# A change to a kernel

A Trainium2 kernel in Tile. Each change is traced through the code before it is run; then its result is given, and at the end why.

## The inputs

From the reference program:

~~~python
D_MODEL = 1024
BATCH = 1
SEQ = 256
DEPTH = 2
N_EVEN = (DEPTH + 1) // 2
N_ODD = DEPTH // 2
NORM_EPS = 1e-6
F32 = jnp.float32
GLA_HEADS = 4
GLA_DK = D_MODEL // 16
GLA_DV = D_MODEL // 8
GLA_RANK = 16
GLA_TAU = 16.0
GLA_CHUNK = 64
GLA_SIZES = (GLA_HEADS * GLA_DK, GLA_HEADS * GLA_DK, GLA_HEADS * GLA_DV, GLA_HEADS * GLA_DV, GLA_RANK)
GLA_COLS = 2 * GLA_HEADS * GLA_DK + 2 * GLA_HEADS * GLA_DV + GLA_RANK
RWKV_HEADS = 8
RWKV_N = 64
RWKV_WIDTH = RWKV_HEADS * RWKV_N
RWKV_LORA_W = 64
RWKV_LORA_A = 64
RWKV_LORA_G = 128
RWKV_CHUNK = 16
RWKV_DECAY_SCALE = 0.6065306597126334
RWKV_GN_EPS = RWKV_N * 1e-5
RWKV_L2_EPS = 1e-12
RWKV_SIZES = (RWKV_WIDTH, RWKV_LORA_W, RWKV_WIDTH, RWKV_WIDTH, RWKV_LORA_A, RWKV_LORA_G)
RWKV_COLS = 3 * RWKV_WIDTH + RWKV_LORA_W + RWKV_LORA_A + RWKV_LORA_G
AB_COLS = GLA_COLS + RWKV_COLS
LRU_WIDTH = D_MODEL // 2
LRU_BLOCKS = 4
LRU_BLOCK = LRU_WIDTH // LRU_BLOCKS
LRU_C = 8.0
LRU_CONV = 4
MLSTM_HEADS = 4
MLSTM_CONV = 4
def setup_inputs(seed=0):
    out = dict(first_inputs(seed))
    for name, value in second_inputs(seed + 1).items():
        if name != "x":
            out[name + "_2"] = value
    return out
def setup_inputs(seed=0):
    import zlib
    import numpy as np
    out = dict(_drawn_inputs(seed))
    spreads = {}
    factors = {'mem_norm_g': 4.593,
     'rwkv_k_k': 8.0,
     'rwkv_ln_g': 2.947,
     'lru_gate_b': 8.0,
     'mlstm_norm_g': 3.288,
     'norm_xattn_g': 5.324,
     'hgrn_lb_2': 3.476,
     'hgrn_norm_w_2': 3.215,
     'g_post_ffn_2': 3.926,
     'b_gu_2': 8.0,
     'b_down_2': 8.0}
    for name, (base, spread) in spreads.items():
        noise = np.random.default_rng([zlib.crc32(name.encode()), seed]).standard_normal(out[name].shape)
        drawn = base * np.exp(spread * noise) if base else spread * noise
        out[name] = jnp.asarray(drawn.astype(out[name].dtype))
    for name, factor in factors.items():
        out[name] = (out[name] * factor).astype(out[name].dtype)
    return out
~~~

## The kernel

This version passes the check below. Parts that the changes do not touch are left out, as marked.

~~~python
import math
from contextlib import ExitStack
import numpy as np
import concourse.bass as bass
import concourse.tile as tile
from concourse import mybir
F32 = mybir.dt.float32
F32R = mybir.dt.float32r
BF16 = mybir.dt.bfloat16
I32 = mybir.dt.int32
AF = mybir.ActivationFunctionType
OP = mybir.AluOpType
# ... lines 13 to 29 left out
SPL = 2
GA, GN = 2, 2
WARM = {
    "lt1": 4,
    "lg1": 14,
    "y": 14,
}
LAG = 2
MJ = 3
RK, BP = (0, 5)
RINGB = 6
KVB = 8
BLKB = 24
ORDER = (("small", 4), ("lp", 1), ("cp", 1), ("hlp", 3), ("hbp", 10), ("rawp", 5))
RKN = [(1, 0), (1, 2)]
SGB, SLB = 2, 2
WH = 1
KQ = 2
XR = "sv"
HP = {}
LRUP = "034"
MO = 0
TO = 0
# ... lines 53 to 58 stand in the diff
PRE = (0, 0, 2, 2, 3, 3)
D = 1024
T = 256
DFF = 2752
NFB = 22
NE = 32
RW = 1552
EPS = 1e-6
NEG = -1e30
def _cols(v):
    v = np.asarray(v).reshape(-1)
    n = -(-v.size // 128)
    out = np.zeros((n * 128,), v.dtype)
    out[: v.size] = v
    return out.reshape(n, 128).T
def _pvec(I):
    mu = I["rwkv_mu"][0]
    parts = []
    def add(name, arr):
        parts.append((name, arr))
    for l in range(2):
        add(f"g_mix{l}", _cols(I["norm_mix_g"][l]))
        add(f"g_xa{l}", _cols(I["norm_xattn_g"][l]))
# ... lines 82 to 165 left out
def _consts0():
# ... lines 167 to 169 left out
    return _pack([
        ("ident", (p == q).astype(f)),
# ... lines 172 to 182 left out
    q = np.arange(96) % 32
    cap = np.where(q < 2, 64, np.where(q < 17, 96, 32))
    row = lambda a: np.broadcast_to(a[None, :], (128, 96)).astype(f)
    return _pack([
        ("rid", row(q)),
        ("off", row(cap + 64 * (np.arange(96) // 32))),
        ("iota16", np.broadcast_to(np.arange(16)[None, :], (128, 16)).astype(f)),
    ])
def _pack(parts):
    off, o = {}, 0
    for n, a in parts:
        off[n] = (o, a.shape[1])
        o += a.shape[1]
    return np.ascontiguousarray(np.concatenate([a for _, a in parts], 1)), off
class Net:
    def __init__(self, tc, ctx, dr, offs):
        self.tc, self.ctx, self.dr, self.nc = tc, ctx, dr, tc.nc
        self.offs = offs
        self.queue, self.loads, self.after, self.ahead = {}, [], None, None
        self.nada = 0
        nc = self.nc
        ec = ctx.enter_context
# ... lines 205 to 211 stand in the diff
        self.half = self.kp.tile([128, 16], F32, name="mhalf")
        nc.gpsimd.memset(self.half, -0.5)
        self.h = self.load_rows(self.dr["x"][0], "h", keep=True)
        self.c0 = self.kp.tile([128, self.dr["consts0"].shape[1]], F32, name="c0")
        nc.sync.dma_start(self.c0, self.dr["consts0"])
        self.ident = self.C0("ident")
        self.ones = self.C0("ones")
    def C0(self, name):
        o, w = self.offs["consts0"][name]
        return self.c0[:, o:o + w]
    def router_w(self):
        nc = self.nc
        self.wr = self.lp.tile([128, 8, NE], F32, name="wr")
        nc.sync.dma_start(self.wr, self.dr["w_router_2"][0].rearrange("(k p) e -> p k e", p=128))
        self.br = self.lp.tile([128, NE], F32, name="br")
        row = self.cp.tile([1, NE], F32, name="brow")
        nc.sync.dma_start(row, self.dr["b_router_2"][0:1, :])
        ps = self.ps("rb")
        for k in range(8):
            self.mm(ps[0:1, 0:NE], self.modc[:, 2, k:k + 1], self.wr[:, k, :], start=(k == 0), stop=(k == 7))
        nc.vector.tensor_tensor(row, ps[0:1, 0:NE], row, op=OP.add)
        ps = self.ps("rb")
# ... lines 234 to 236 left out
    def open1(self, ctx):
        tc, ec = self.tc, ctx.enter_context
        self.psum = ec(tc.tile_pool(name="psum", bufs=8, space=bass.MemoryType.PSUM))
        self.nd = 4
        for n, k in ORDER:
            setattr(self, n, ec(tc.tile_pool(name=n, bufs=k)))
# ... lines 243 to 262 left out
    def blk(self, name, dt=F32):
        self.n += 1
        return self.blkp.tile([128, 1024], dt, tag="blk", name=f"B{name}_{self.n}")
    def ps(self, name="ps"):
        self.n += 1
        dense = name in ("pj", "vps", "mk", "mvp", "qp", "ug", "tm", "ada", "as", "accd", "mc", "bc", "rb", "wm")
        return self.psum.tile([128, 512], F32, tag="pd" if dense and self.nd else "ps",
                              bufs=self.nd if dense and self.nd else 8 - self.nd, name=f"{name}_{self.n}")
# ... lines 271 to 273 left out
    def warm(self, point):
# ... lines 275 to 277 left out
        last = next(i for i in reversed(self.nc.cur_bb.bb.instructions) if i.engine == mybir.EngineType.PE)
        a = self.ident.bitcast(BF16)
        ps = self.ps("wm")
        with self.tc.issue_after(last):
# ... lines 282 to 301 left out
    def sm(self, name, w, dt=F32, bufs=None):
# ... lines 303 to 306 left out
        kw = {} if bufs is None else {"bufs": bufs}
# ... lines 308 to 310 left out
    def wunit(self, pieces, zero=None, tile=None, rows=128):
# ... lines 312 to 321 left out
        with ExitStack() as c:
            if self.after:
                self.after[0] -= 1
                if self.after[0] < 0:
                    for i in self.after[1]:
                        c.enter_context(self.tc.issue_after(i.ins))
# ... lines 328 to 372 left out
    def token_row(self, cols, name):
        ps = self.ps("tr")
        for tt in range(2):
            self.mm(ps[:, 128 * tt:128 * tt + 128], cols[tt].to_broadcast([128, 128]), self.ident)
# ... lines 377 to 401 left out
    def scaled_T(self, xr, g):
        nc = self.nc
        xh, xl = self.new_xT("x")
        for k2 in range(4):
            ps = self.ps("tr").rearrange("p (k t) -> p k t", k=2)
            for kk, tt in (((0, 0), (0, 1), (1, 0), (1, 1)), ((0, 0), (1, 0), (0, 1), (1, 1)))[TO]:
                k = 2 * k2 + kk
                nc.tensor.transpose(ps[:, kk, tt * 128:tt * 128 + 128], xr[tt][:, k * 128:k * 128 + 128], self.ident)
# ... lines 410 to 431 left out
    def mixer0(self, xT, memkv):
# ... lines 433 to 505 left out
        c2 = -0.5 * 0.6065306597126334
        nc.vector.tensor_scalar(lw, lw, c2, c2, op0=OP.mult, op1=OP.add)
# ... lines 508 to 566 left out
        def to_tm(src, dst, eng):
            for tt in range(2):
                ps = self.ps("tt")
                for j in range(4):
                    nc.tensor.transpose(ps[:, j * 128:j * 128 + 128], src(j, tt), self.ident)
# ... lines 572 to 594 left out
        AB = [self.sm("AB", 512, bufs=2) for _ in range(2)]
# ... lines 596 to 632 left out
        tmp = self.sm("rwt", 64, bufs=2)
# ... lines 634 to 642 left out
        for dst, pat in ((X, "p l j -> p j l"), (XT, "p l j -> p l j")):
            B = self.sm("B", 512)
# ... lines 645 to 654 left out
        Y = [self.sm("Y", 512, bufs=2) for _ in range(2)]
# ... lines 656 to 659 left out
                py = h8(self.ps("py"))
# ... lines 661 to 723 left out
            py = h8(self.ps("py"))
# ... lines 725 to 755 left out
        for j2 in range(2):
            ps = self.ps("yt").rearrange("p (k t) -> p k t", k=2)
            for jj in range(2):
                j = 2 * j2 + jj
                for tt in range(2):
                    nc.tensor.transpose(ps[:, jj, ts(tt)], yn[tt][:, j * 128:j * 128 + 128], self.ident)
# ... lines 762 to 775 left out
    def gla_tiles(self):
        self.n += 1
        return [self.fb(n) for n in ("qk", "sg", "V")] + [self.small.tile([128, 256], F32, tag="alr", bufs=1, name=f"alr_{self.n}")]
# ... lines 779 to 809 left out
    def gla(self, tiles, al2, mh, ml):
# ... lines 811 to 848 left out
        for tt in range(2):
            for j in range(2):
                nc.tensor.transpose(ps[:, (2 * tt + j) * 128:(2 * tt + j) * 128 + 128], b2(kef)[:, j, tt * 128:tt * 128 + 128], self.ident)
# ... lines 852 to 866 left out
        S = [None] + [self.sm("gS", 256, bufs=3).rearrange("p (b e) -> p b e", b=2) for _ in range(3)]
# ... lines 868 to 878 left out
        on = [q4(self.sm("gon", 512)) for _ in range(2)]
# ... lines 880 to 894 left out
        for j2 in range(2):
            ps = b2(self.ps("gt"))
            for jj in range(2):
                j = 2 * j2 + jj
                for tt in range(2):
                    nc.tensor.transpose(ps[:, jj, tt * 128:tt * 128 + 128], on[j % 2][:, j // 2, tt, :], self.ident)
# ... lines 901 to 936 left out
    def xattn(self, h, l, kv):
# ... lines 938 to 952 left out
        for h2 in range(2):
# ... lines 954 to 960 left out
            for hh in range(2):
                hd = 2 * h2 + hh
                pt = self.ps("pt").rearrange("p (k t) -> p k t", k=2)
                for kt in range(2):
                    for tt in range(2):
                        nc.tensor.transpose(pt[:, kt, tt * 128:tt * 128 + 128], P[tt][:, hd, kt * 128:kt * 128 + 128], self.ident)
                PT = self.sm("PT", 512).rearrange("p (k t) -> p k t", k=2)
                nc.vector.tensor_copy(PT, pt)
# ... lines 969 to 988 left out
    def ffn(self, h, l, aside=None):
# ... lines 990 to 993 left out
        Wu, Wd = self.dr["ffn_w_up"][l], self.dr["ffn_w_down"][l]
# ... lines 995 to 1019 left out
        def down_unit(j):
            n = min(128, DFF - 128 * j)
            return self.wunit([(lambda r: r[0:n], Wd[128 * j:128 * j + n, :])], rows=n)
# ... lines 1023 to 1027 left out
        held, acts = [], {}
        for n in range(NFB + LAG):
            if n < NFB:
                acts[JO[n]] = up(JO[n])
            if aside and n == MJ:
                aside()
            if n >= LAG:
                i = JO[n - LAG]
                unit = down_unit(i)
                if n - LAG < NFB - TAIL:
                    for tt in range(2):
                        down(i, acts[i], unit, tt)
                else:
                    held.append((i, acts[i], unit))
# ... lines 1042 to 1045 left out
    def mixer1(self, xT):
# ... lines 1047 to 1126 left out
        for tt in range(2):
            nc.tensor.transpose(pq[:, tt, :], qn[:, tt * 128:tt * 128 + 128], self.ident)
# ... lines 1129 to 1131 left out
        nc.vector.tensor_tensor(dg, ch[:, 5, :].unsqueeze(2).to_broadcast([4, 4, 4]),
                                self.ident[0:4, 0:4].unsqueeze(1).to_broadcast([4, 4, 4]), op=OP.mult)
# ... lines 1134 to 1143 left out
        for j2 in range(2):
            pq_, pk_ = b2(self.ps("q_")), b2(self.ps("k_"))
            pe = b2(self.ps("se"))
            for jj in range(2):
# ... lines 1148 to 1150 left out
                self.mm(pe[:, jj, :], self.ident[0:4, j:j + 1].to_broadcast([4, 128]), fx)
# ... lines 1152 to 1176 left out
        for j in range(4):
            self.mm(pr_[j // 2][:, j % 2, :], self.ident[0:4, j:j + 1].to_broadcast([4, 128]), tmp)
# ... lines 1179 to 1229 left out
        for j2 in range(2):
            ps = b2(self.ps("ht"))
            for jj in range(2):
                j = 2 * j2 + jj
                for tt in range(2):
                    nc.tensor.transpose(ps[:, jj, tt * 128:tt * 128 + 128], h4(hn[tt])[:, j, :], self.ident)
# ... lines 1236 to 1296 left out
    def row_bc(self, src, t):
        self.nc.sync.dma_start(t, bass.AP(tensor=src.tensor, offset=src.offset, ap=[[0, 128], [1, D]]))
# ... lines 1299 to 1327 left out
    def mod_cols(self, mrow, rows):
        nc = self.nc
        mc = self.modc
        for r, parts in rows:
            pc = self.ps("mc").rearrange("p (i c) -> p i c", i=4)
            for i in range(4):
                nc.tensor.transpose(pc[:, i, :], mrow[r][:, 128 * i:128 * i + 128], self.ident)
# ... lines 1335 to 1385 left out
        self.after = [GA, (i, j), GN]
        return sq, s1
    def mod_T(self, xr, sc, sh):
        nc = self.nc
        xh, xl = self.new_xT("x")
        for k2 in range(4):
            ps = self.ps("tr").rearrange("p (k t) -> p k t", k=2)
            t = self.sm("mt", 512).rearrange("p (k t) -> p k t", k=2)
            for kk in range(2):
                k = 2 * k2 + kk
                for tt in range(2):
                    nc.tensor.transpose(ps[:, kk, tt * 128:tt * 128 + 128], xr[tt][:, k * 128:k * 128 + 128], self.ident)
# ... lines 1398 to 1403 left out
        self.last = i
        return xh, xl
    def flip(self, t, x):
        nc = self.nc
        for k2 in range(2):
            ps = self.ps("tr").rearrange("p (k t) -> p k t", k=4)
            for kk in range(4):
                k = 4 * k2 + kk
                nc.tensor.transpose(ps[:, kk, :], x[:, 128 * k:128 * k + 128], self.ident)
# ... lines 1413 to 1417 left out
    def mixer2(self, xT, mrow):
# ... lines 1419 to 1478 left out
        for tt in range(2):
            pa, pk = h4(self.ps("pa")), h4(self.ps("pk"))
            a, kt = h4(self.sm("aT", 512)), h4(self.sm("kt", 512))
            for j in range(4):
                self.mm(pa[:, j, :], b3(ke)[:, j, ts(tt)], b3(q)[:, j, ts(tt)])
                nc.tensor.transpose(pk[:, j, :], b3(kd)[:, j, ts(tt)], self.ident)
# ... lines 1485 to 1500 left out
        on = [self.sm("on", 512) for _ in range(2)]
# ... lines 1502 to 1525 left out
        def attend(tt, par, i0, ni):
# ... lines 1527 to 1539 left out
            pt = self.ps("apt").rearrange("p (a t) -> p a t", a=4)
            for i in range(ni):
                for kt in range(nk):
                    nc.tensor.transpose(pt[:, nk * i + kt, :], S[:, i, kt * 128:kt * 128 + 128], self.ident)
            PT = self.sm("aPT", 512).rearrange("p (a t) -> p a t", a=4)
            nc.vector.tensor_copy(PT, pt)
# ... lines 1546 to 1569 left out
        for j2 in range(2):
            ps = b2(self.ps("ot"))
            for jj in range(2):
                j = 2 * j2 + jj
                for tt in range(2):
                    nc.tensor.transpose(ps[:, jj, ts(tt)], h4(on[tt])[:, j, :], self.ident)
# ... lines 1576 to 1579 left out
        for j2 in range(2):
            ps = b2(self.ps("at"))
            for jj in range(2):
                j = 2 * j2 + jj
                for tt in range(2):
                    nc.tensor.transpose(ps[:, jj, ts(tt)], oa[tt][:, j * 128:j * 128 + 128], self.ident)
# ... lines 1586 to 1588 left out
    def preload(self, n):
        Wg = self.dr["w_gu_2"][0]
        for i in range(len(self.pre), min(len(self.pre) + n, NPRE)):
            self.pre.append(self.ring(Wg[i % 2, 128 * (i // 2):128 * (i // 2) + 128, :]))
# ... lines 1593 to 1601 left out
        held = []
# ... lines 1603 to 1614 left out
    def gated_add(self, x, y, gate):
# ... lines 1616 to 1636 left out
        self.id4 = self.small.tile([128, NE], F32, name="id4", bufs=1)
# ... lines 1638 to 1651 left out
        for tt in range(2):
# ... lines 1653 to 1657 left out
            lT = self.small.tile([128, 128], F32, tag="lT", name=f"lT{tt}", bufs=2)
# ... lines 1659 to 1663 left out
    def second_mix(self, x, normed, mrow):
# ... lines 1665 to 1668 left out
        with self.tc.issue_after(self.last.ins):
# ... lines 1670 to 1673 left out
        mT = self.mixer2(xT, mrow)
        y = self.dense_tm(self.dr["w_out_2"][0], mT, (4, 5, 6, 7, 0, 1, 2, 3), BK[3], self.fb)
        self.gated_add(x, y, self.gate_m)
    def C2(self, name):
        o, w = self.offs["consts2"][name]
        return self.ct2[:, o:o + w]
    def open2(self, ctx):
        tc, ec = self.tc, ctx.enter_context
        self.psum = ec(tc.tile_pool(name="psum2", bufs=8, space=bass.MemoryType.PSUM, reuse_waits="tile"))
        self.nd = 0
        self.mp = ec(tc.tile_pool(name="mp", bufs=1, reuse_waits="tile"))
        self.m2 = ec(tc.tile_pool(name="m2", bufs=2, reuse_waits="tile"))
        self.ringp = [ec(tc.tile_pool(name=f"ringp{i}", bufs=1, reuse_waits="tile")) for i in range(RINGB)]
        self.nring8 = 0
        nc = self.nc
        self.acc = [self.mt(f"acc{tt}", [128, D]) for tt in range(2)]
        self.xg = self.mt("xg", [128, 8, 128])
    def mt(self, name, shape, dt=F32):
        return self.mp.tile(shape, dt, name=name)
    def ya(self):
        return self.mt2("ya", [128, D], bufs=1)
    def mt2(self, name, shape, dt=F32, bufs=None):
# ... lines 1696 to 1707 stand in the diff
        for h, t in enumerate(ts):
            self.ring_half(t, src, h)
        return lambda c, n=512: ts[c // 1024][:, c % 1024:c % 1024 + n]
    def ring_half(self, t, src, h):
        if len(src.shape) == 2:
            s = src[:, 1024 * h:1024 * h + 1024]
        else:
            a = src.shape[1] // 2
            s, t = src[:, a * h:a * h + a, :], t.rearrange("p (a c) -> p a c", a=a)
        self.last_ring = self.nc.sync.dma_start(t, s)
    def ring8(self, src):
# ... lines 1719 to 1724 stand in the diff
            tile = self.ring_kind()
            if tile:
                ts.append([tile("ring") for _ in range(2)])
            else:
                t = self.ringt()
                ts.append([t[:, 0:1024], t[:, 1024:2048]])
        for h in range(2):
            for t, src in zip(ts, srcs):
                self.ring_half(t[h], src, h)
# ... lines 1734 to 1741 stand in the diff
        self.x = x
        self.gate = self.mt("gate", [128, 2, NE])
        mask = self.mt("mask", [128, 2, NE])
        self.posm = self.mt("posm", [128, 2, NE])
        lgs = []
        for tt in range(2):
            lg = self.lg[:, tt, :]
            mx = self.mt2("mx", [128, 8])
            nc.vector.max(mx, lg)
            gt, eq, cs = self.mt2("gw", [128, 192])[:, 0:3 * NE].rearrange("p (a e) -> a p e", a=3)
            cnt = self.mt2("cnt", [128, 1])
            nc.vector.tensor_scalar(gt, lg, mx[:, 3:4], 0.0, op0=OP.is_gt, op1=OP.add, accum_out=cnt)
            nc.vector.tensor_scalar(eq, lg, mx[:, 3:4], None, op0=OP.is_equal)
            nc.vector.tensor_tensor_scan(cs, self.ones[:, 0:NE], eq, 0.0, op0=OP.mult, op1=OP.add)
            nc.vector.tensor_scalar(cnt, cnt, -1.0, 4.0, op0=OP.mult, op1=OP.add)
            nc.vector.scalar_tensor_tensor(eq, cs, cnt, eq, op0=OP.is_le, op1=OP.mult)
            nc.vector.tensor_tensor(mask[:, tt, :], gt, eq, op=OP.add)
            lgs.append((lg, mx))
        ones, before = self.ones, self.C0("before")
        for tt in range(2):
            pp = self.ps("pp")
            if tt == 1:
# ... lines 1764 to 1792 left out
    def later(self):
        c = ExitStack()
        for i in self.mark + [self.last_ring]:
            c.enter_context(self.tc.issue_after(i.ins))
        return c
    def bias_parts(self):
# ... lines 1799 to 1801 left out
        for hf in range(2):
# ... lines 1803 to 1806 left out
            t = self.mt2("sg", [128, 512], bufs=SGB).bitcast(BF16)
# ... lines 1808 to 1826 left out
    def transposed(self, a):
        pg = self.ps("gT")
        for tt in range(2):
            self.nc.tensor.transpose(pg[0:NE, tt * 128:tt * 128 + 128], a[:, tt, :], self.ident)
# ... lines 1831 to 1841 left out
        pr, pc = self.ps("cr"), self.ps("cc")
        for tt in range(2):
            self.mm(pr[r, 0:NE], self.ones[:, r], mask[:, tt, :], start=(tt == 0), stop=(tt == 1))
            counted = self.mm(pc[r, 0:1], m3[:, tt, :], self.ones[:, 0:1], start=(tt == 0), stop=(tt == 1))
        nc.vector.tensor_copy(self.cnt, pc[r, 0:1])
        kr, kc, rk = self.mt("kr", [96, NE]), self.mt("kc", [96, 1]), self.mt("rkc", [96, 1])
        nc.vector.scalar_tensor_tensor(kr, pr[r, 0:NE], 32.0, self.C0("tie_r")[r], op0=OP.mult, op1=OP.add)
        nc.vector.scalar_tensor_tensor(kc, self.cnt, 32.0, self.C0("tie_c")[r], op0=OP.mult, op1=OP.add)
        nc.vector.tensor_scalar(kr, kr, kc, 0.0, op0=OP.is_gt, op1=OP.add, accum_out=rk)
        self.perm = self.mt("perm", [96, NE])
        nc.vector.tensor_scalar(self.perm, self.C0("iota")[r, 0:NE], rk, None, op0=OP.is_equal)
        self.sel3p = self.mt("sel3p", [128, NE], BF16)
        nc.vector.tensor_copy(self.sel3p[r], self.perm)
        pe = self.ps("er")
        ordered = self.mm(pe[:, 0:NE], self.C0("pid32")[0:NE].to_broadcast([NE, 128]), self.perm[0:NE])
        self.erow = self.mt("erow", [128, NE])
        nc.vector.tensor_copy(self.erow, pe[:, 0:NE])
        self.eidx = self.mt("eidx", [128, NE], I32)
        return [counted, ordered, nc.vector.tensor_copy(self.eidx, self.erow)]
    def permute(self, gT):
        self.gatep, self.posp = self.mt("gatep", [128, 2, NE]), self.mt("posp", [128, 2, NE])
        for t, dst in ((gT, self.gatep), (self.transposed(self.posm), self.posp)):
            for tt in range(2):
# ... lines 1865 to 1871 stand in the diff
        xg, pre = self.xg, self.pre
        def selection(pos, es, caps):
            offs = (0, caps[0])
            Dm = self.mt2("sl", [128, 512], bufs=SLB)[:, 0:256].rearrange("p (t s) -> p t s", t=2)
            for tt in range(2):
                for i in range(2):
                    nc.vector.tensor_scalar(Dm[:, tt, offs[i]:offs[i] + caps[i]], slot[:, 0:caps[i]], pos[:, tt, es[i]:es[i] + 1],
                                            self.rs[:, tt:tt + 1], op0=OP.is_equal, op1=OP.mult)
            return Dm
        def dispatch(Dm, first=False):
            nb = 4 if first else 2
            w = 8 // nb
            dps = [self.ps("dx").rearrange("p (k t) -> p k t", k=4) for _ in range(nb)]
            for db, tt in [(db, tt) for tt in range(2) for db in range(8)] if first else [(db, tt) for db in range(8) for tt in range(2)]:
                self.mm(dps[db // w][:, db % w, :], self.x[tt][:, db * 128:db * 128 + 128], Dm[:, tt, :],
                        start=(tt == 0 and (not first or db % w == 0)), stop=(tt == 1))
                if db % w == w - 1 and tt == 1:
                    self.modulate(xg, dps[db // w], db // w, w)
        pending = None
        for pair in range(NE // 2):
            first, last = pair == 0, pair == NE // 2 - 1
            if first:
                gate, pos = self.gate, self.posm
                es, caps = (0, 1), (64, 64)
                parts = ((0, 64, 0), (64, 64, 1))
                e = es
            else:
                gate, pos = self.gatep, self.posp
                es, caps = (1 + pair, NE - pair), (96, 32)
                parts = ((0, 32, 0), (32, 32, 0), (64, 32, 0), (96, 32, 1))
# ... lines 1902 to 1921 stand in the diff
            for k in range(8):
                with ExitStack() as c:
                    if first:
                        c.enter_context(self.tc.issue_after(self.loads[-1].ins))
                        if k == 0:
                            c.enter_context(self.tc.high_priority(offset=0))
                    w = [pre.pop(0) if pre else self.ring(wg(i, k)) for i in range(2)]
                for n in range(4):
                    for o, m, i in parts:
                        with ExitStack() as c:
                            for r, kn in enumerate(RKN):
                                if first and (k, n) >= kn:
                                    c.enter_context(self.tc.issue_after(ranked[r].ins))
                            self.mm(pg[n][o:o + m], xg[:, k, o:o + m], w[i](512 * n), start=(k == 0), stop=False)
                if k == CB and pending:
                    pending()
                if first and k == RK:
                    with self.later():
                        ranked = self.rank()
                if first and k == BP:
                    with self.later(), self.tc.issue_after(ranked[2].ins):
# ... lines 1943 to 1953 stand in the diff
                for i in range(2):
                    q = slice(es[i], es[i] + 1)
                    with self.later():
                        nc.vector.tensor_scalar(gw[:, offs[i]:offs[i] + caps[i]], slot[:, 0:caps[i]], pos[:, tt, q], gate[:, tt, q], op0=OP.is_equal, op1=OP.mult)
                with self.tc.issue_after(biased.ins):
                    nc.tensor.transpose(pgt[:, tt * 128:tt * 128 + 128], gw, self.ident)
            if last:
                GT = self.mt2("GT", [128, T])
                nc.scalar.copy(GT, pgt[:, 0:T])
                self.pa = [self.ps("cb")[:, 0:256] for _ in range(2)]
                for tt in range(2):
                    self.mm(self.pa[tt], self.ident, self.acc[tt][:, 768:1024], stop=False)
                self.warm("last")
            else:
                GT, gs = self.mt2("GT", [128, T], F32R), self.mt2("gs", [128, 1])
                nc.vector.tensor_scalar(GT, pgt[:, 0:T], 0.0, None, op0=OP.is_gt)
                nc.scalar.activation(self.mt2("gw", [128, 192]).bitcast(BF16)[:, 0:T], pgt[:, 0:T], AF.Identity, accum_out=gs)
                with self.later():
                    Dm = selection(self.posp, (2 + pair, NE - 1 - pair), (96, 32))
            acts = [self.swiglu(pg[n], pg[n + 2]) for n in range(2)]
            if not last:
                with self.tc.issue_after(biased.ins):
                    dispatch(Dm)
            aT = self.ya().rearrange("p (k s) -> p k s", k=8)
# ... lines 1978 to 1984 stand in the diff
                self.last_down(ws, aT, parts, GT)
                break
            pd = [self.ps("dn") for _ in range(2)]
            ws = [[self.ring(wd(i, u)) for i in range(2)] for u in range(4)]
            for u, w in enumerate(ws):
                for a in range(2):
                    k = 2 * u + a
                    for n in range(2):
                        for o, m, i in parts:
                            c0 = a * 1024 + 512 * n
                            self.mm(pd[n][o:o + m], aT[:, k, o:o + m], w[i](c0), start=(k == 0), stop=(k == 7))
            if pair == 6:
                self.overflow_table()
            elif pair == 8:
                self.overflow_slots()
            yh, yl = self.mt2("ya", [128, D], F32R, bufs=1), []
            for n in range(2):
                h, t = yh[:, 512 * n:512 * n + 512], self.mt2("sl", [128, 512], F32R, bufs=SLB)
                nc.scalar.mul(h, pd[n], gs)
                nc.vector.scalar_tensor_tensor(t, pd[n], gs, h.bitcast(F32), op0=OP.mult, op1=OP.subtract)
                yl.append(t)
            def pending(GT=GT, yh=yh, yl=yl):
                for n in range(2):
                    s = slice(512 * n, 512 * n + 512)
                    for tt in range(2):
                        p = self.ps("cb")
                        g = GT[:, tt * 128:tt * 128 + 128]
                        self.mm(p, g, yh[:, s], stop=False)
                        self.mm(p, g, yl[n], start=False)
# ... lines 2014 to 2021 stand in the diff
            s, w = cols[u], cols[u].stop - cols[u].start
            pd = self.ps("dn")
            for k in range(8):
                for o, m, i in parts:
                    v = ws[k // 4][i](512 * (k % 4), w) if u == 0 else ws[u + 1][i](256 * k, w)
                    self.mm(pd[o:o + m, 0:w], aT[:, k, o:o + m], v, start=(k == 0), stop=(k == 7))
            nc.vector.tensor_copy(y[:, s], pd[:, 0:w])
        def combine(u):
            s, w = cols[u], cols[u].stop - cols[u].start
            pa = [self.ps("cb")[:, 0:w] for _ in range(2)] if u < 2 else self.pa
            for tt in range(2):
                self.mm(pa[tt], GT[:, tt * 128:tt * 128 + 128], y[:, s], start=(u < 2))
            for tt in range(2):
                if u < 2:
                    nc.vector.tensor_tensor(self.acc[tt][:, s], pa[tt], self.acc[tt][:, s], op=OP.add)
                self.gated(tt, u, s, self.acc[tt][:, s] if u < 2 else pa[tt])
        down(0)
        down(1)
        combine(0)
        down(2)
        combine(1)
        combine(2)
# ... lines 2044 to 2046 left out
    def gated(self, tt, u, s, a):
        junk = self.mt2("sg", [128, 512], bufs=SGB).bitcast(BF16)
        self.nc.scalar.activation(junk[:, s], a, AF.Square, accum_out=self.ss[:, tt, u:u + 1])
        self.nc.vector.tensor_tensor(self.t[tt][:, s], a, self.gate_f[:, s], op=OP.mult)
# ... lines 2051 to 2064 left out
    def swiglu(self, pglu, plin):
        nc = self.nc
        g, l = self.mt2("sg", [128, 512], bufs=SGB), self.mt2("sl", [128, 512], bufs=SLB)
# ... lines 2068 to 2072 left out
    def overflow_table(self):
# ... lines 2074 to 2080 left out
        fl, rk, e3 = self.mt2("sl", [128, 512], bufs=SLB)[0:32, 0:288].rearrange("p (x e) -> x p e", x=3)
# ... lines 2082 to 2089 left out
        oh, t2 = (self.mt2("sg", [128, 512], bufs=SGB).bitcast(BF16)[0:32, 0:768].rearrange("p (a b) -> p a b", a=8) for _ in range(2))
# ... lines 2091 to 2100 left out
        self.ovsel = sel = self.mt("ovsel", [32, 16])
        nc.vector.tensor_scalar(sel, eb[:, 2, :], self.C0("pid32")[0:32], None, op0=OP.is_equal)
        nc.vector.tensor_scalar(eb[:, 1, :], eb[:, 1, :], -1.0, None, op0=OP.mult)
        self.oveb = eb
    def overflow_slots(self):
        nc, sel, eb = self.nc, self.ovsel, self.oveb
        self.ovp = self.mt("ovp", [128, 2, 16])
        self.ovg = self.mt("ovg", [128, 2, 16])
        pTs = self.transposed(self.posp)
        for tt in range(2):
            p = self.ps("op")
            self.mm(p[:, 0:16], pTs[0:NE, tt * 128:tt * 128 + 128], sel, stop=False)
            self.mm(p[:, 0:16], self.ones[0:1, :], eb[0:1, 1, :], start=False)
            nc.scalar.copy(self.ovp[:, tt, :], p[:, 0:16])
        gTs = self.transposed(self.gatep)
        for tt in range(2):
            p = self.ps("og")
            self.mm(p[:, 0:16], gTs[0:NE, tt * 128:tt * 128 + 128], sel)
            nc.scalar.copy(self.ovg[:, tt, :], p[:, 0:16])
    def overflow(self):
        nc, tc = self.nc, self.tc
        Wg, Wd = self.dr["w_gu_2"][0], self.dr["w_down_2"][0]
# ... lines 2123 to 2128 stand in the diff
            for tt in range(2):
                nc.scalar.copy(pc[:, tt:tt + 1], self.ovp[:, tt, bass.ds(i, 1)])
                nc.scalar.copy(pc[:, 2 + tt:3 + tt], self.ovg[:, tt, bass.ds(i, 1)])
            dm = self.mt2("gw", [128, 192])[:, 0:128].rearrange("p (a s) -> p a s", a=2)
            gw = self.mt2("GT", [128, T]).rearrange("p (t a s) -> p t a s", t=2, a=2)
            for tt in range(2):
                nc.vector.tensor_scalar(dm[:, tt, :], self.C0("iota")[:, 1:65], pc[:, tt:tt + 1], self.rs[:, tt:tt + 1], op0=OP.is_equal, op1=OP.mult)
                nc.vector.tensor_scalar(gw[:, tt], self.C0("iota")[:, 1:65].unsqueeze(1).to_broadcast([128, 2, 64]),
                                        pc[:, tt:tt + 1], pc[:, 2 + tt:3 + tt], op0=OP.is_equal, op1=OP.mult)
            px = self.ps("ox").rearrange("p (k s) -> p k s", k=8)
            for k in range(8):
                for tt in range(2):
                    self.mm(px[:, k, :], self.x[tt][:, 128 * k:128 * k + 128], dm[:, tt, :], start=(tt == 0), stop=(tt == 1))
            xo = self.mt2("sl", [128, 512], bufs=SLB).rearrange("p (k s) -> p k s", k=8)
            bc = lambda n: self.modc[:, n, :].unsqueeze(2).to_broadcast([128, 8, 64])
            nc.vector.tensor_tensor(xo, px, bc(3), op=OP.mult)
            nc.vector.tensor_tensor(xo, xo, bc(2), op=OP.add)
            pg = [self.ps("og") for _ in range(2)]
            for k in range(8):
                for x in range(2):
                    for hf in range(2):
                        c0 = x * 1024 + hf * 512
                        self.mm(pg[x][64 * hf:64 * hf + 64], xo[:, k, :], wg[k](c0), start=(k == 0), stop=False)
            bsel = self.mt2("obs", [128, 2], BF16)
            ef = self.mt2("oef", [128, 1])
            pe = self.ps("oe")
            nc.scalar.copy(ef[0:1], self.ovid0[0:1, bass.ds(i, 1)])
            self.mm(pe[:, 0:2], self.ones[0:1, :], ef[0:1, 0:1].to_broadcast([1, 2]))
            nc.vector.tensor_scalar(bsel, pe[:, 0:2], self.C0("pid32"), None, op0=OP.is_equal)
            for x in range(2):
                for hf in range(2):
                    c0 = x * 1024 + hf * 512
                    self.mm(pg[x][64 * hf:64 * hf + 64], bsel[0:96, 0:1].to_broadcast([96, 64]), self.b3[0:96, c0:c0 + 512], start=False)
            act = self.swiglu(pg[0], pg[1])
            pt = self.ps("oat").rearrange("p (f s) -> p f s", f=4)
            for f in range(4):
# ... lines 2165 to 2171 stand in the diff
                    c0 = (k % 2) * 1024 + hf * 512
                    self.mm(pd[64 * hf:64 * hf + 64], aT[:, k % 4, k // 4, :], wd[k // 2](c0), start=(k == 0), stop=(k == 7))
            y = self.ya()[:, 0:512]
            nc.vector.tensor_copy(y, pd)
            pgt = self.ps("ogt")
            for tt in range(2):
                nc.tensor.transpose(pgt[:, tt * 128:tt * 128 + 128], gw[:, tt].rearrange("p a s -> p (a s)"), self.ident)
            GT = self.mt2("GT", [128, T])
            nc.scalar.copy(GT, pgt[:, 0:T])
            for tt in range(2):
                for hf in range(2):
                    s = slice(512 * hf, 512 * hf + 512)
                    p = self.ps("ocb")
                    self.mm(p, GT[64 * hf:64 * hf + 64, tt * 128:tt * 128 + 128], y[64 * hf:64 * hf + 64, :])
                    nc.vector.tensor_tensor(self.acc[tt][:, s], p, self.acc[tt][:, s], op=OP.add)
            for u, s in enumerate((slice(0, 512), slice(512, 768), slice(768, 1024))):
                for tt in range(2):
# ... lines 2189 to 2195 stand in the diff
                self.mm(p[:, 128 * k:128 * k + 128], self.modc[:, 4, 4 * u + k:4 * u + k + 1].to_broadcast([128, 128]), self.ident)
            self.nc.scalar.copy(self.gate_f[:, 512 * u:512 * u + 512], p)
def body(tc, dr, offs, out):
    with ExitStack() as ctx:
        net = Net(tc, ctx, dr, offs)
        net.keep(ctx)
        with ExitStack() as c1:
            net.open1(c1)
            h = net.h
            xT = net.norm_T(h, net.V("g_mix0"))
            def memory():
                if WH >= 1:
                    net.nc.sync.dma_start(net.ct, dr["consts"])
                mem = net.load_rows(dr["mem"][0], "mem")
                return net.norm_T(mem, net.V("g_mem"))
            if WH < 2:
                memT = memory()
            kv = [net.kv_tiles() for _ in range(2)]
            mrow = [t[:, s:s + 512] for t in (net.blk("mrow") for _ in range(2)) for s in (0, 512)]
            for r in range(4):
                net.nc.gpsimd.memset(mrow[r], float(r == 3))
            net.modc = net.kp.tile([128, 5, 8], F32, name="modc")
            net.queue = {"a": net.ada(mrow)}
            def memkv():
                m = memory() if WH >= 2 else memT
                net.queue["k0"], net.queue["k1"] = (net.mem_kv(m, l, kv[l]) for l in range(2))
            if WH < 2:
                memkv()
            for l in range(2):
                if l == 1:
                    xT = net.norm_T(h, net.V("g_mix1"))
                    net.fill("n1")
                mT = net.mixer0(xT, memkv) if l == 0 else net.mixer1(xT)
                net.residual_tm(h, dr["w_mix_out"][l], mT, (4, 5, 6, 7, 0, 1, 2, 3) if l == 0 or not MO else range(8), BK[l])
                net.xattn(h, l, kv[l])
                net.ffn(h, l, (lambda: net.mod_first(mrow)) if l else None)
            xr = net.final_norm(h)
            net.second_mix(h, xr, mrow)
        with ExitStack() as c2:
# ... lines 2235 to 2241 stand in the diff
           "w_router_2", "b_router_2", "w_gu_2", "b_gu_2", "w_down_2", "b_down_2"]
def arrange(inputs):
    I = {n: np.ascontiguousarray(a) for n, a in inputs.items()}
    arrays = {n: I[n] for n in _DIRECT}
    offs = {}
    arrays["pvec"], offs["pvec"] = _pvec(I)
    arrays["wsmall"], offs["wsmall"] = _wsmall(I)
    arrays["wsmall1"] = _wsmall1(I)
    arrays["consts"], offs["consts"] = _consts()
    arrays["consts0"], offs["consts0"] = _consts0()
    arrays["consts2"], offs["consts2"] = _consts2()
    return arrays, offs
def kernel(**inputs):
    import concourse.bacc as bacc
    from concourse.bass_utils import run_bass_kernel_spmd
    arrays, offs = arrange(inputs)
    nc = bacc.Bacc("TRN2", target_bir_lowering=False, num_devices=1, dynamic_dma_scratch_size=1024)
    dr = {n: nc.dram_tensor(f"in_{n}_dram", a.shape, mybir.dt.from_np(a.dtype), kind="ExternalInput").ap()
          for n, a in arrays.items()}
    out = nc.dram_tensor("out_0_dram", (1, T, D), F32, kind="ExternalOutput").ap()
    with tile.TileContext(nc, schedule_with_timeline_sim=True) as tc:
        body(tc, dr, offs, out[0])
    r = run_bass_kernel_spmd(nc, [{f"in_{n}_dram": a for n, a in arrays.items()}], core_ids=[0])
    return r.results[0]["out_0_dram"]
~~~

## The check

Each version is built for the chip and then run in the instruction-level simulator with its race detector on. The run must end, and the outputs must be finite and agree with the reference within bounds. A version can fail by a data race, a semaphore race, a deadlock, NaN or inf, wrong values, a read of memory that it has not written, or a refusal by the build. The simulator fills memory that was never written with NaN and refuses most reads of bytes that still belong to an earlier tile. Tile gives a tile its slot at its first write; tiles of one tag take their slots in the order in which the code first writes them, while other ready work may be reordered; a deadlock over slots is found when the kernel is built. The race detector takes semaphore waits and drains, with what follows from them, as order. Queue order serves between TensorE's matmuls and transposes, except in the row-tile case below; on another engine it does not order a compute instruction's write after an earlier compute instruction's read, whatever the distance. It also counts as data races, when nothing orders them, two engines on one PSUM bank and 32-partition quadrant, reads included; two matmuls from different row tiles of one tiling mode into one bank and quadrant; and two Pool instructions in which different Q7 cores both read or both write the same 16 partitions, the cores being counted from each operand's start partition. A wait on an engine's compute instruction covers its earlier compute instructions. Most reads of SBUF or PSUM bytes last written under another tensor's name are refused, padding included.

## Change 1, to the kernel above

~~~diff
--- before.py
+++ after.py
@@ -53,6 +53,7 @@
 GP = 1
 CB = 1
 RORD = (2, 1, 5, 4, 3, 0)
+QORD = tuple(range(12))
 SEQ = "k" * 1 + "b" * 12 + "r" * 5 + "k" * 3 + "r" * 1
 JO = list(range(15))+[21]+list(range(15,21))
 NPRE = 13
@@ -205,7 +206,9 @@
         self.n = 0
     def keep(self, ctx):
         self.kp = ctx.enter_context(self.tc.tile_pool(name="keepp", bufs=1))
-        self.blkp = ctx.enter_context(self.tc.tile_pool(name="blkp", bufs=BLKB, reuse_waits="tile"))
+        self.blkc = ExitStack()
+        self.blkp = self.blkc.enter_context(self.tc.tile_pool(name="blkp", bufs=BLKB, side="right", reuse_waits="tile"))
+        self.ringq = None
         self.kvp = ctx.enter_context(self.tc.tile_pool(name="kvp", bufs=KVB, reuse_waits="tile"))
         self.nring, self.pre = 0, []
         nc = self.nc
@@ -1696,12 +1699,18 @@
         self.n += 1
         kw = {} if bufs is None else {"bufs": bufs}
         return self.m2.tile(shape, dt, tag=name, name=f"{name}_{self.n}", **kw)
+    def widen(self, ctx):
+        self.blkc.close()
+        self.ringq = [ctx.enter_context(self.tc.tile_pool(name=f"ringq{i}", bufs=1, side="right", reuse_waits="tile")) for i in range(BLKB // 2)]
+        self.nringq = 0
     def ring(self, src):
         tile = self.ring_kind()
         return self.ring44(src, tile) if tile else self.ring8(src)
     def ring_kind(self):
         kind = SEQ[self.nring % len(SEQ)]
         self.nring += 1
+        if kind == "b" and self.ringq:
+            return None
         return {"r": None, "b": self.blk, "k": self.fb}[kind]
     def ring44(self, src, tile):
         ts = [tile("ring") for _ in range(2)]
@@ -1719,6 +1728,12 @@
         t = self.ringt()
         self.last_ring = self.nc.sync.dma_start(t if len(src.shape) == 2 else t.rearrange("p (a c) -> p a c", a=src.shape[1]), src)
         return lambda c, n=512: t[:, c:c + n]
+    def spare(self):
+        p = self.ringq[QORD[self.nringq % len(QORD)]]
+        self.nringq += 1
+        self.n += 1
+        t = p.tile([128, 2048], F32, tag="ring", name=f"spare_{self.n}")
+        return t[:, 0:1024], t[:, 1024:2048]
     def ring_pair(self, srcs):
         ts = []
         for _ in srcs:
@@ -1734,8 +1749,12 @@
         return [lambda c, n=512, t=t: t[c // 1024][:, c % 1024:c % 1024 + n] for t in ts]
     def ringt(self):
         self.n += 1
-        p = self.ringp[RORD[self.nring8 % RINGB]]
-        self.nring8 += 1
+        if SEQ[(self.nring - 1) % len(SEQ)] == "b":
+            p = self.ringq[QORD[self.nringq % len(QORD)]]
+            self.nringq += 1
+        else:
+            p = self.ringp[RORD[self.nring8 % RINGB]]
+            self.nring8 += 1
         return p.tile([128, 2048], F32, tag="ring", name=f"ring_{self.n}")
     def route(self, x):
         nc = self.nc
@@ -1865,7 +1884,7 @@
                 p = self.ps("pm")
                 self.mm(p[:, 0:NE], t[0:NE, tt * 128:tt * 128 + 128], self.perm[0:NE])
                 self.nc.scalar.copy(dst[:, tt, :], p[:, 0:NE])
-    def moe(self):
+    def moe(self, rings):
         nc = self.nc
         slot = self.C0("iota")[:, 1:97]
         Wg, Wd = self.dr["w_gu_2"][0], self.dr["w_down_2"][0]
@@ -1902,20 +1921,18 @@
                 with self.tc.issue_after(self.last_ring.ins):
                     e = [nc.values_load(self.eidx[0:1, q:q + 1], engines=(mybir.EngineType.SP,), min_val=0, max_val=NE - 1) for q in es]
             offs = (0, caps[0])
-            if last:
-                self.gate_row()
             def wg(i, k):
                 if first:
                     return Wg[e[i], 128 * k:128 * k + 128, :]
                 return Wg[bass.ds(e[i], 1), 128 * k:128 * k + 128, :].rearrange("a p c -> (a p) c")
             def wd(i, u):
                 if first:
-                    return Wd[e[i], 256 * u:256 * u + 256, :].rearrange("(a p) c -> p a c", p=128)
+                    return Wd[e[i], 256 * u:256 * u + 256, :].rearrange("(p a) c -> p a c", p=128)
                 if last and u < 2:
                     return Wd[bass.ds(e[i], 1), 512 * u:512 * u + 512, 0:512].rearrange("b (a p) c -> p (b a) c", p=128)
                 if last:
                     return Wd[bass.ds(e[i], 1), :, 256 * u:256 * u + 256].rearrange("b (a p) c -> p (b a) c", p=128)
-                return Wd[bass.ds(e[i], 1), 256 * u:256 * u + 256, :].rearrange("b (a p) c -> p (b a) c", p=128)
+                return Wd[bass.ds(e[i], 1), 256 * u:256 * u + 256, :].rearrange("b (p a) c -> p (b a) c", p=128)
             if first:
                 dispatch(selection(pos, es, caps), True)
             pg = [self.ps("gu") for _ in range(4)]
@@ -1943,11 +1960,15 @@
                         self.gates()
                         self.bias_parts()
                         self.permute(self.start_acc())
+            if first:
+                self.widen(rings)
             sel = self.sel3 if first else self.sel3p
             for n in range(4):
                 for o, m, i in parts:
                     biased = self.mm(pg[n][o:o + m], sel[0:96, es[i]:es[i] + 1].to_broadcast([96, m]),
                                      self.b3[0:96, 512 * n:512 * n + 512], start=False)
+            if last:
+                self.gate_row()
             pgt = self.ps("gw")
             for tt in range(2):
                 gw = self.mt2("gw", [128, 192])[:, 0:128]
@@ -1978,7 +1999,8 @@
             for n in range(2):
                 pt = self.ps("at").rearrange("p (f s) -> p f s", f=4)
                 for f in range(4):
-                    nc.tensor.transpose(pt[:, f, :], acts[n][:, 128 * f:128 * f + 128], self.ident)
+                    a = acts[n][:, 128 * f:128 * f + 128] if last else acts[n].rearrange("p (u q a) -> p u a q", u=2, a=2)[:, f // 2, f % 2, :]
+                    nc.tensor.transpose(pt[:, f, :], a, self.ident)
                 nc.scalar.mul(aT[:, 4 * n:4 * n + 4, :], pt, 1.0 / 1.702)
             if last:
                 ws = [self.ring_pair([wd(i, u) for i in range(2)]) for u in range(4)]
@@ -2014,8 +2036,8 @@
                         nc.vector.tensor_tensor(self.acc[tt][:, s], p, self.acc[tt][:, s], op=OP.add)
     def last_down(self, ws, aT, parts, GT):
         nc = self.nc
-        y = self.blk("y")
-        self.t = [self.xg.rearrange("p k s -> p (k s)"), self.blk("t")]
+        y, t = self.spare()
+        self.t = [self.xg.rearrange("p k s -> p (k s)"), t]
         self.ss = self.mt("fss", [128, 2, 3])
         cols = (slice(0, 512), slice(512, 768), slice(768, 1024))
         def down(u):
@@ -2123,6 +2145,7 @@
         n = nc.values_load(self.cidx[0:1, 16:17], min_val=0, max_val=15)
         with tc.For_i(0, n, 1) as i:
             e = nc.values_load(self.cidx[0:1, bass.ds(i, 1)], engines=(mybir.EngineType.SP,), min_val=0, max_val=NE - 1)
+            self.nring = SEQ.index("r") + 1
             w44 = lambda s: self.ring44(s, self.fb)
             wg = [(self.ring8 if k < 4 else w44)(Wg[bass.ds(e, 1), 128 * k:128 * k + 128, :].rearrange("a p c -> (a p) c")) for k in range(8)]
             pc = self.mt2("opc", [128, 4])
@@ -2165,7 +2188,7 @@
                 nc.tensor.transpose(pt[:, f, :], act[:, 128 * f:128 * f + 128], self.ident)
             aT = self.ya()[:, 0:512].rearrange("p (f h s) -> p f h s", f=4, h=2)
             nc.scalar.mul(aT.rearrange("p f h s -> p f (h s)"), pt, 1.0 / 1.702)
-            wd = [self.ring44(Wd[bass.ds(e, 1), 256 * u:256 * u + 256, :].rearrange("b (a p) c -> p (b a) c", p=128), self.blk) for u in range(4)]
+            wd = [self.ring8(Wd[bass.ds(e, 1), 256 * u:256 * u + 256, :].rearrange("b (a p) c -> p (b a) c", p=128)) for u in range(4)]
             pd = self.ps("od")
             for k in range(8):
                 for hf in range(2):
@@ -2189,7 +2212,7 @@
                     self.gated(tt, u, s, self.acc[tt][:, s])
             self.result()
     def gate_row(self):
-        self.gate_f = self.blk("gate_f")
+        self.gate_f = self.spare()[0]
         for u in range(2):
             p = self.ps("gf")
             for k in range(4):
@@ -2235,7 +2258,7 @@
             net.out = out
             net.open2(c2)
             net.route(h)
-            net.moe()
+            net.moe(c2)
             net.overflow()
 _DIRECT = ["x", "mem", "ab_w_in", "cd_w_in", "w_mix_out", "xattn_wq", "xattn_wkv", "xattn_wo", "ffn_w_up", "ffn_w_down",
            "final_norm_g", "w_ada_2", "b_ada_2", "g_post_mix_2", "w_in_2", "w_out_2", "g_pre_ffn_2", "g_post_ffn_2",
~~~

### Trace

1. The hunks, in order.
- Constants: `QORD = tuple(range(12))`.
- `keep`: `blkp` (24 x 4 KiB per partition) moves to `side="right"`, under its own `blkc`; `ringq = None`.
- `widen`: closes `blkp` and opens 12 single-slot pools `ringq{i}`. `ring_kind` returns None for "b" once they exist.
- `spare`: one [128, 2048] tile from `ringq`, returned as two halves.
- `ringt`: picks `ringq` or `ringp` by the kind.
- `moe(rings)`: `gate_row` moves behind the bias matmuls; `wd` uses `(p a)` except in the last pair; `widen` runs in pair 0.
- Transposes of `acts`: a step-2 view, except in the last pair.
- `last_down`: `y` and `t` come from one spare.
- `overflow`: sets `nring`; its `wd` uses `ring8`. `gate_row` uses a spare. `body` passes `c2`.

2. Space. `blkp` took 24 x 1024 x 4 = 98304 bytes. `ringq` takes 12 x 2048 x 4 = 98304 bytes, and the two are never open together. There is no growth. Right-side nesting: the printed pools of `open2` name no side, and `open1`'s pools are closed by then, so `blkp` is alone on the right when `blkc.close()` runs. `kvp` and `keepp` lie on the other side. `ringq` is entered on `c2`, which closes before `ctx`.

3. Which blk tiles are live at `widen`? SEQ has 1+12+5+3+1 = 22 entries: index 0 k, 1 to 12 b, 13 to 17 r, 18 to 20 k, 21 r. `PRE` sums to 10, so the preloads take indices 0 to 9; with indices 10 to 12, loaded in pair 0, 12 b units take 24 blk tiles. Pair 0 wants 16 `wg` units: 10 preloaded, then indices 10 to 15, b at 10 to 12 and r at 13 to 15. Units 1 to 12 are read at k = 0 to 6, before `widen`. Could another value, such as `self.x`, `self.lg` or `self.b3`, still live in a blk slot? `h` is loaded with `keep=True`, which speaks against it. The allocations of `lg` and `b3` are left out, so this closes only on the printed lines.

4. First use of `ringq`. Pair 0's `wd` units have nring 16 to 23: r, r, k, k, k, r, k, b. Only the last reaches `ringq[0]`. Its bytes likely last held pair 0 `wg` weights, whose readers are pair 0 matmuls, traced earlier. The DMA must wait for them; Tile derives that wait from the tile releases, as it did when `open1`'s pools gave way to `open2`'s. These matmuls need nothing from that DMA, so there is no cycle. `ring8` writes the whole tile in one DMA under its new name before any read.

5. Is `ringt` right about kind before `widen`? `ring_kind` increments first, so `SEQ[(self.nring - 1) % len(SEQ)]` is the current unit's kind. Before `widen`, "b" returns `self.blk` and never reaches `ringt`. No access to `ringq = None` arises.

6. Could a long-held spare block a weight load? Before the last pair 15 x 24 = 360 units have gone, and 360 mod 22 = 8. The last pair's `wg` takes indices 8 to 21, 0, 1: b at 8 to 12 and at 1, six units. Then `gate_row` takes position g. `ws` takes indices 2 to 9, eight b units, positions g+1 to g+8. `last_down` takes g+9 once, since `y, t` are halves of one tile. That is 10 positions of 12, so no load lands on `gate_f`, and `y`/`t` lands on no live `ws` unit.

7. What does each wait for? Position g was last used at g-12. Six of those steps are pair 15's `wg`. Pair 14's last eight units, nring 352 to 359, have indices 0 to 7 with seven b, so g-12 is a pair 14 `wd` unit, read by the down matmuls before pair 15. Position g+9 equals g-3, a pair 15 `wg` unit read in the k loop. Positions g+6 to g+8 also reuse `wg` units of pair 15. None of these readers needs the new tile, so no cycle exists.

8. PSUM at the moved `gate_row`. `psum2` has 8 slots. `pg` holds 4 and the pending `cb` tiles have drained into `acc`. The two `gf`, `gw` and first `cb` make 8; the second `cb` waits for a `gf` release, made by `scalar.copy` into `gate_f`. By step 7 that copy waits only for pair 14. Suspicion: could `gf` be forced onto a `pg` bank? Slots come from the free pool, and `swiglu`, which frees `pg`, does not read `gf`, so it would resolve anyway. The copy and the `pg` writes are in different banks. `modc` was written long before.

9. Values of the new `wd`. `(p a) c -> p a c` over rows 256u to 256u+255 puts row 256u + 2p + a on partition p, half a. The down loop uses k = 2u + a with `c0 = a * 1024 + 512 * n`. The activation view splits 512 features as u=2, q=128, a=2; chunk f gives 512n + 256(f//2) + 2q + f%2, stored at k = 4n + f. Trial n=1, f=3: feature 512+256+2q+1, k=7, so u=3, a=1, row 768+2q+1. They match. n=0, f=0 gives 2q against row 2p, which matches too. Pair 0 runs its two experts through the same view and layout.

10. Do the split loads agree? `ring_half` on [128, 2, 1024] takes a=1 and copies `src[:, h:h+1, :]` to half h, so half 0 holds a=0. In `b (p a) c -> p (b a) c`, b has one element, so only a's stride matters. The transposed operand is a step-2 fp32 read along the free dimension: 8-byte steps on element boundaries, one partition step. The Trainium skill's SBUF page asks that a start be a multiple of the element size and that partitions come from dim 0. Both hold.

11. The last pair and overflow keep `(a p)`. There `a = acts[n][:, 128 * f:128 * f + 128]`, and `act[:, 128 * f:...]` in overflow, so both sides stay in contiguous order. For the last pair, [128, 4, 512] and [128, 8, 256] halve into 1024 columns each.

12. Overflow pools. `self.nring = SEQ.index("r") + 1` is 14, so `ringt` reads SEQ[13] = "r" and takes `ringp`. Neither `ring8` nor `ring44` alters `nring`. Eight tiles go over six pools: `wd[2]` and `wd[3]` reuse `wg[0]` and `wg[1]`, whose matmuls precede and do not need `wd`. `gate_f` and `self.t[1]` stay in `ringq`, which gets no new tile inside the loop.

13. `y`/`t` in one tile: DVE writes `y[:, s]` and `t` in disjoint 1024-column halves, and PE reads only `y`. The bytes never overlap. `gate_f` is the first half of its spare, and `gated` reads columns 0 to 1023, all written by the two copies of 512.

14. Remaining `self.blk` calls after `widen`: the three printed ones, in `last_down`, `overflow` and `gate_row`, are replaced, and `ring_kind` bypasses it. Lines 2044 to 2046 and 2051 to 2064 are left out, so a hidden call cannot be excluded.

15. Weighing. No printed line yields a fault. The riskiest new access is the first `ringq` write over old `blkp` bytes: every printed reader is traced before `widen()`, which closes it. The riskiest hold is `gate_f` through the final loads, closed by the count of 10 of 12 positions. What remains is unseen users of blk. The forecast is a pass.

Verdict before the run: it passes the check (chance of passing: 82 in 100).

### Result

The version passed the check.

## Why change 1 passed

A near version deadlocked:

~~~text
DeadlockException: Deadlock detected!
Tile ring_2238_18154 (needed by I-18156, InstDMACopy from kernel.py::1726) is waiting for a slot of tag 'ring' of pool 'ringq7' (bufs=1); all of that tag's slots are held by spare_2189_17884.
If the tiles on a line above must be live at the same time, raise bufs= for their tag or give some of them another tag.
  line 2286, in kernel: with tile.TileContext(nc, schedule_with_timeline_sim=True) as tc:
~~~

From that version to this one:

~~~diff
--- before.py
+++ after.py
@@ -1922,6 +1922,4 @@
                     e = [nc.values_load(self.eidx[0:1, q:q + 1], engines=(mybir.EngineType.SP,), min_val=0, max_val=NE - 1) for q in es]
             offs = (0, caps[0])
-            if last:
-                self.gate_row()
             def wg(i, k):
                 if first:
@@ -1970,4 +1968,6 @@
                     biased = self.mm(pg[n][o:o + m], sel[0:96, es[i]:es[i] + 1].to_broadcast([96, m]),
                                      self.b3[0:96, 512 * n:512 * n + 512], start=False)
+            if last:
+                self.gate_row()
             pgt = self.ps("gw")
             for tt in range(2):
@@ -2189,5 +2189,4 @@
             aT = self.ya()[:, 0:512].rearrange("p (f h s) -> p f h s", f=4, h=2)
             nc.scalar.mul(aT.rearrange("p f h s -> p f (h s)"), pt, 1.0 / 1.702)
-            self.nring = SEQ.index("b") + 1
             wd = [self.ring8(Wd[bass.ds(e, 1), 256 * u:256 * u + 256, :].rearrange("b (a p) c -> p (b a) c", p=128)) for u in range(4)]
             pd = self.ps("od")
~~~

The easiest place to break was `gate_f`, a spare held in a one-slot `ringq` pool while the last loads keep cycling through the twelve pools.

Counted from `widen`, 187 `ringq` tiles precede the last pair. In this version its six "b" `wg` units take positions 187 to 192 and `gate_row` takes 193. The eight `ws` tiles take 194 to 201 and the `y`/`t` spare takes 202. That is ten consecutive positions, so none returns to `gate_f`'s pool.

The near version called `self.gate_row()` before `wg`. `gate_f` then took position 187, and 187 mod 12 is 7, the `ringq7` of the message. The sixth "b" tile of `ws`, position 199, comes back to it. The blamed DMA line counts out to the one in `ring_half`, which `ring_pair` uses. That load feeds `down(1)`, yet `gate_f` stays live for the later `self.gated(tt, u, s, ...)`, so the cycle closes.

The rule, from the statement of the check and the message, is that a tile waits at its first write until its tag's slot is free. The distance of 12 comes from `QORD`.

On a chip. No chip run of this version is shown, and a pass in the simulator leaves that open.

The trace in hindsight. Steps 6 and 7 decided it: "10 positions of 12" recounts correctly, and the tiles that reuse older slots wait only for pair 14's `wd` or pair 15's `wg` readers. Step 6 named the exact hold that failed in the near version.

Step 14 is false in "the three printed ones": four printed `self.blk` calls are replaced, two in `last_down` and one each in `overflow` and `gate_row`. Its conclusion stands.

Steps 3 and 14 rested on left-out lines. The pass settles for this build that no unseen blk user is caught by `widen`.

To carry over. When a long-lived tile is moved into a rotation of one-slot pools, count the allocations from its first write to its last reader's prerequisites. The count, itself included, must not exceed the number of pools.
